# A change to a kernel

A Trainium2 kernel in Tile. Each change is traced through the code before it is run; then its result is given, and at the end why.

## The inputs

From the reference program:

~~~python
D_MODEL = 1024
BATCH = 1
SEQ = 256
DEPTH = 2
D_CONV = D_MODEL // 2
D_POOL = D_MODEL // 2
CONV_K = 31
POOL_WINDOWS = (2, 4, 8, 16)
N_POOL_GROUPS = len(POOL_WINDOWS)
POOL_GROUP = D_POOL // N_POOL_GROUPS
POOL_OUT_GROUP = D_MODEL // N_POOL_GROUPS
N_BRANCHES = 2
D_IN = 2 * D_CONV + D_POOL + N_BRANCHES * D_MODEL
N_EXPERT_GROUPS = 4
EXPERTS_PER_GROUP = 8
N_EXPERTS = N_EXPERT_GROUPS * EXPERTS_PER_GROUP
TOP_K = 2
D_EXPERT = D_MODEL // 4
N_MOD = 6
EPS = 1e-6
kernel_name = "hybrid_conformer_pool_hmoe_adaln"
_drawn_inputs = setup_inputs
def setup_inputs(seed: int = 0) -> dict:
    key = jax.random.key(seed)
    ks = jax.random.split(key, 24)
    f32 = jnp.float32
    nrm = lambda k, shape, scale: (jax.random.normal(k, shape, f32) * scale)
    return {
        "x": nrm(ks[0], (BATCH, SEQ, D_MODEL), 1.0),
        "c": nrm(ks[1], (BATCH, D_MODEL), 1.0),
        "mixer_norm_g": 1.0 + nrm(ks[2], (DEPTH, D_MODEL), 0.05),
        "w_ada": nrm(ks[3], (DEPTH, D_MODEL, N_MOD * D_MODEL), 0.5 * D_MODEL ** -0.5),
        "b_ada": nrm(ks[4], (DEPTH, N_MOD * D_MODEL), 0.02),
        "w_in": nrm(ks[5], (DEPTH, D_MODEL, D_IN), D_MODEL ** -0.5),
        "conv_w": nrm(ks[6], (DEPTH, CONV_K, D_CONV), CONV_K ** -0.5),
        "conv_b": nrm(ks[7], (DEPTH, D_CONV), 0.02),
        "conv_ln_g": 1.0 + nrm(ks[8], (DEPTH, D_CONV), 0.05),
        "conv_ln_b": nrm(ks[9], (DEPTH, D_CONV), 0.02),
        "w_conv_out": nrm(ks[10], (DEPTH, D_CONV, D_MODEL), D_CONV ** -0.5),
        "b_conv_out": nrm(ks[11], (DEPTH, D_MODEL), 0.02),
        "pool_w": nrm(ks[12], (DEPTH, N_POOL_GROUPS, POOL_GROUP, POOL_OUT_GROUP), POOL_GROUP ** -0.5),
        "pool_scale": 1.0 + nrm(ks[13], (DEPTH, D_MODEL), 0.1),
        "w_out": nrm(ks[14], (DEPTH, D_MODEL, D_MODEL), D_MODEL ** -0.5),
        "ffn_norm_g": 1.0 + nrm(ks[15], (DEPTH, D_MODEL), 0.05),
        "w_router_group": nrm(ks[16], (DEPTH, D_MODEL, N_EXPERT_GROUPS), D_MODEL ** -0.5),
        "b_router_group": nrm(ks[17], (DEPTH, N_EXPERT_GROUPS), 0.01),
        "w_router_expert": nrm(ks[18], (DEPTH, D_MODEL, N_EXPERTS), D_MODEL ** -0.5),
        "b_router_expert": nrm(ks[19], (DEPTH, N_EXPERTS), 0.01),
        "w_expert_gate": nrm(ks[20], (DEPTH, N_EXPERTS, D_MODEL, D_EXPERT), D_MODEL ** -0.5),
        "w_expert_up": nrm(ks[21], (DEPTH, N_EXPERTS, D_MODEL, D_EXPERT), D_MODEL ** -0.5),
        "w_expert_down": nrm(ks[22], (DEPTH, N_EXPERTS, D_EXPERT, D_MODEL), D_EXPERT ** -0.5),
        "final_norm_g": 1.0 + nrm(ks[23], (D_MODEL,), 0.05),
    }
def setup_inputs(seed=0):
    import zlib
    import numpy as np
    out = dict(_drawn_inputs(seed))
    spreads = {}
    factors = {'mixer_norm_g': 2.668,
     'conv_b': 5.169,
     'conv_ln_g': 3.905,
     'conv_ln_b': 7.336,
     'b_conv_out': 6.111,
     'b_router_group': 25.222,
     'b_router_expert': 19.291}
    for name, (base, spread) in spreads.items():
        noise = np.random.default_rng([zlib.crc32(name.encode()), seed]).standard_normal(out[name].shape)
        drawn = base * np.exp(spread * noise) if base else spread * noise
        out[name] = __import__('jax').numpy.asarray(drawn.astype(out[name].dtype))
    for name, factor in factors.items():
        out[name] = (out[name] * factor).astype(out[name].dtype)
    return out
~~~

## The kernel

This version passes the check below. Parts that the changes do not touch are left out, as marked.

~~~python
from contextlib import ExitStack
import concourse.bass as bass
import concourse.tile as tile
from concourse import mybir
from concourse._compat import with_exitstack
F32 = mybir.dt.float32
F32R = mybir.dt.float32r
BF = mybir.dt.bfloat16
I32 = mybir.dt.int32
U32 = mybir.dt.uint32
AF = mybir.ActivationFunctionType
OP = mybir.AluOpType
AX = mybir.AxisListType
E = mybir.EngineType
PSUM = bass.MemoryType.PSUM
P = 128
D = 1024
KC = D // P
SEQ = 256
TT = SEQ // P
DEPTH = 2
DCONV = 512
CONV_K = 31
WINDOWS = (2, 4, 8, 16)
NG = 4
EPG = 8
NE = NG * EPG
DE = 256
EPS = 1e-6
CAP = 64
SPC = 256
NCHUNK = SEQ * 2 // SPC
LAST = SEQ * 2 - CAP
RING = 14
SPARE = {"X0": ("mixers", 84), "wh": ("mixers", 84), "hT": ("mixers", 24), "bigA": ("routed", 84), "bigB": ("routed", 84)}
RC = 8 + NE
BIG = 3.0e38
LEAD = 2
START = {0: ((0, 0), 0, 1, 4, 2, 5, 3, 6, 7, (0, 1), (1, 0), (1, 1)),
         1: ((0, 0), (0, 1), 0, 1, 4, 2, 5, 3, 6, 7, (1, 0), (1, 1))}
DIV_DVE = {0, 1, 2, 3}
FILL = (12, 24)
TAPS1, TAPS2 = 7, 6
ON_DVE = {2, 4, 6, 8, 30, 32, 34, 35, 36, 38}
@with_exitstack
def trunk(ctx, tc, x, c, mixer_norm_g, w_ada, b_ada, w_in, conv_w, conv_b, conv_ln_g, conv_ln_b,
          w_conv_out, b_conv_out, pool_w, pool_scale, w_out, ffn_norm_g,
          w_router_group, b_router_group, w_router_expert, b_router_expert,
          w_expert_gate, w_expert_up, w_expert_down, final_norm_g, out):
    nc = tc.nc
    cst = ctx.enter_context(tc.tile_pool(name="cst", bufs=1))
    ring = ctx.enter_context(tc.tile_pool(name="ring", bufs=RING))
    work = ctx.enter_context(tc.tile_pool(name="work", bufs=1))
    two = ctx.enter_context(tc.tile_pool(name="two", bufs=2))
    psA = ctx.enter_context(tc.tile_pool(name="psA", bufs=2, space=PSUM))
    psB = ctx.enter_context(tc.tile_pool(name="psB", bufs=2, space=PSUM))
    psT = ctx.enter_context(tc.tile_pool(name="psT", bufs=1, space=PSUM))
    psD = ctx.enter_context(tc.tile_pool(name="psD", bufs=3, space=PSUM))
    def pa(shape):
        return psA.tile(shape, F32, name="pa", tag="pa")
    def pb(shape):
        return psB.tile(shape, F32, name="pb", tag="pb")
    def pt(shape):
        return psT.tile(shape, F32, name="pt", tag="pt")
    def pd(shape):
        return psD.tile(shape, F32, name="pd", tag="pd")
    stream = []
    tiles = {}
    small = []
    held = {}
    spare = {}
    finished = set()
    state = {"issued": 0, "mixers": -1, "routed": -1}
    def plan(key, src, shape, q=None):
        stream.append((key, src, shape, q))
    def trickle():
        if small:
            dst, src = small.pop(0)
            nc.sync.dma_start(out=dst, in_=src)
    def room(key, q):
        if sum(k not in finished for k in held) < RING:
            held[key] = 1
            return ring.tile([P, 2048], F32, name="wt", tag="wt")
        if q is not None:
            for tag, (when, last) in SPARE.items():
                if state[when] >= key[1] and q < last and spare.get(tag) in (None, *finished):
                    spare[tag] = key
                    return work.tile([P, 2048], F32, name="wx", tag=tag)
    def issue():
        while state["issued"] < len(stream):
            key, src, (a, b), q = stream[state["issued"]]
            t = room(key, q)
            if t is None:
                return
            v = t[:, :a * b].rearrange("p (a b) -> p a b", b=b)
            if isinstance(src, tuple):
                v = v.rearrange("p (i k) h -> p i k h", i=2)
                for i, sr in enumerate(src):
                    nc.sync.dma_start(out=v[:, i], in_=sr)
            else:
                nc.sync.dma_start(out=v, in_=src)
            tiles[key] = v
            state["issued"] += 1
            trickle()
    def need(*keys):
        return [tiles[k] for k in keys]
    def done(key):
        finished.add(key)
        issue()
    def plan_ada(l, m, part=range(4)):
        v = w_ada[l].rearrange("(p k) n -> p k n", k=KC)
        for i in part:
            plan(("ada", l, m, i), v[:, 2 * i:2 * i + 2, m * D:(m + 1) * D], (2, D))
    def plan_in(l, g):
        v = w_in[l].rearrange("(p k) n -> p k n", k=KC)
        for i in range(2):
            if g < 2:
                c = g * 512 + i * 256
                yield ("in", l, g, i), v[:, :, c:c + 256], (KC, 256)
            else:
                yield ("in", l, g, i), v[:, 4 * i:4 * i + 4, g * 512:(g + 1) * 512], (4, 512)
    def plan_out(l):
        for nm, w, n in (("co", w_conv_out, 2), ("wo", w_out, 4)):
            v = w[l].rearrange("(j p) n -> p j n", p=P)
            for i in range(n):
                plan((nm, l, i), v[:, 2 * i:2 * i + 2, :], (2, D))
# ... lines 127 to 145 left out
    late = {l: [(l, 3), (l, 4)] for l in range(DEPTH)}
    post = {0: [(0, 5), (1, 0), (1, 1)], 1: [(1, 5)]}
    for l in range(DEPTH):
        for a in pre[l]:
# ... lines 150 to 162 left out
        plan_out(l)
        for a in post[l]:
            plan_ada(*a)
        for e in range(0, NE, 2):
            plan_pair(l, e)
    cT = cst.tile([P, KC], F32, name="cT")
    nc.scalar.dma_start(out=cT, in_=c[0].rearrange("(p k) -> p k", k=KC))
    xs = cst.tile([P, TT, D], F32, name="xs")
    for tt in range(TT):
        nc.scalar.dma_start(out=xs[:, tt, :], in_=x[0, tt * P:(tt + 1) * P, :])
    idc = cst.tile([P, P + 4], F32, name="idc")
    ident = idc[:, 2:P + 2]
    ones = cst.tile([P, P], F32, name="ones")
    tri = cst.tile([P, P], BF, name="tri")
    onesb = cst.tile([P, P], BF, name="onesb")
    Q = cst.tile([P, 2, P], F32, name="Q")
    jmp = work.tile([P, P], I32, name="jmp", tag="xn")
# ... lines 180 to 187 left out
    io64 = cst.tile([P, NE], F32, name="io64")
    ioq = cst.tile([P, NE // 2, 2], F32, name="ioq")
    iob = cst.tile([P, NE // 2], F32, name="iob")
    iog = cst.tile([P, NG, EPG], F32, name="iog")
    io32 = cst.tile([P, NE], F32, name="io32")
    io256 = cst.tile([P, SPC], F32, name="io256")
# ... lines 194 to 200 left out
    mhalf = cst.tile([P, 2], F32, name="mhalf")
    nc.vector.memset(mhalf, -0.5)
    deps = cst.tile([P, 1], F32, name="deps")
    nc.vector.memset(deps, EPS)
    rc16 = cst.tile([P, 4, 16], F32, name="rc16")
    io16 = cst.tile([P, 16], F32, name="io16")
# ... lines 207 to 211 left out
    cact = cst.tile([P, KC], F32, name="cact")
    cb = cst.tile([P, KC, 32], F32, name="cb")
    nc.scalar.activation(cact, cT, AF.Silu)
    nc.vector.tensor_copy(cb, cact[:, :, None].to_broadcast([P, KC, 32]))
    L = [{} for _ in range(DEPTH)]
    def small_ada(l):
        s = L[l]
        s["bcol"] = cst.tile([P, 6, KC], F32, name=f"bcol{l}")
        small.append((s["bcol"], b_ada[l].rearrange("(m p k) -> p m k", p=P, k=KC)))
        for nm, v in (("mg", mixer_norm_g), ("fg", ffn_norm_g)):
            s[nm] = cst.tile([P, KC], F32, name=f"{nm}{l}")
            small.append((s[nm], v[l].rearrange("(p k) -> p k", k=KC)))
        for nm in ("A1", "B1", "A2", "B2"):
            s[nm] = cst.tile([P, KC], F32, name=f"{nm}{l}")
    def small_mix(l):
        s = L[l]
        rt = work.tile([P, 2 * P + D], F32, name="rows", tag="hT")
# ... lines 229 to 239 left out
        s["wr"] = wr = work.tile([P, KC, RC], F32, name="wr")
# ... lines 241 to 243 left out
        s["br"] = work.tile([P, RC], F32, name="br")
# ... lines 245 to 248 left out
    def vec_cols(l):
        s = L[l]
        p = pt([P, 2, P])
        for i in range(2):
            nc.tensor.transpose(p[:, i, :], s["rows"][:, i, :], ident)
        col = work.tile([P, 152], F32, name="cols")
        nc.vector.tensor_copy(col[:, :124], p[:, 0, :124])
        nc.vector.tensor_copy(col[:, 124:], p[:, 1, :28])
        s["cw"] = col[:, :124].rearrange("p (k j) -> p k j", j=4)
        s["cb"], s["lg"], s["lb"] = (col[:, i:i + 4] for i in (124, 128, 132))
        s["bo"], s["ps"] = (col[:, i:i + 8] for i in (136, 144))
    def halves(v, h):
        return v.rearrange("p (m k) -> p m k", k=KC)[:, :, 4 * h:4 * h + 4]
    pending = []
    def flush(keep=None):
        held = []
        while pending:
            m, f = pending.pop(0)
            if m == keep:
                held.append((m, f))
            else:
                f()
        pending.extend(held)
    def ada_gen(l, m):
        s = L[l]
        row = m in (2, 5)
        ps = pd([P, 512])
        for i in range(4):
            w, = need(("ada", l, m, i))
            for a in range(2):
                for h in range(2):
                    j = 64 * h + 32 * a
                    nc.tensor.matmul(ps[j:j + 32, :], cb[:, 2 * i + a, :], halves(w[:, a, :], h),
                                     start=i == 0, stop=i == 3)
                    yield
            done(("ada", l, m, i))
        part = two.tile([P, 512], F32, name="part", bufs=3)
        nc.scalar.copy(part, ps)
        def bias(eng):
            pv = part.rearrange("p (m k) -> p m k", k=4)
            for h in range(2):
                r = slice(64 * h, 64 * h + 1)
                eng.tensor_tensor(pv[r], pv[r], halves(s["brow"][r], h), op=OP.add)
        if m == 2:
            bias(nc.gpsimd)
        def fin():
            if row:
                if m == 5:
                    bias(nc.vector)
                s["g1" if m == 2 else "g2"] = g = work.tile([P, D], F32, name="gb")
                for h in range(2):
                    p = pd([P, 512])
                    nc.tensor.matmul(p, Q[:, h, :], part, start=True, stop=True)
                    nc.scalar.copy(halves(g, h), p)
                return
            p = (pt if m in (0, 3) else pd)([P, 4, P])
            pk = part.rearrange("p (m k) -> p k m", k=4)
            for k in range(4):
                nc.tensor.transpose(p[:, k, :], pk[:, k, :], ident)
            nm = {0: "B1", 1: "A1", 3: "B2", 4: "A2"}[m]
            nc.vector.tensor_reduce(out=s[nm].rearrange("p (h k) -> p k h", h=2),
                                    in_=p[:, :, ::32].rearrange("p k (h a) -> p k h a", h=2), axis=AX.X, op=OP.add)
            nc.vector.tensor_tensor(s[nm], s[nm], s["bcol"][:, m, :], op=OP.add)
            if nm[0] == "A":
                nc.vector.scalar_tensor_tensor(s[nm], s[nm], 1.0, s["mg" if nm == "A1" else "fg"],
                                               op0=OP.add, op1=OP.mult)
        pending.append((m, fin))
    def square(tt, h, dst, ss):
        hs = slice(h * 512, (h + 1) * 512)
        nc.scalar.activation(dst[:, hs], xs[:, tt, hs], AF.Square, scale=float(D) ** -0.5, accum_out=ss[:, h:h + 1])
    def rms_scale(tt, ss):
        sm = two.tile([P, 1], F32, name="sm")
        nc.vector.scalar_tensor_tensor(sm, ss[:, 0:1], ss[:, 1:2], deps, op0=OP.add, op1=OP.add)
        rs = two.tile([P, 1], F32, name="rs", bufs=4)
        nc.gpsimd.tensor_tensor(rs, sm, mhalf[:, :1], op=OP.pow)
        return rs
    def mm3(o, ah, al, bh, bl, start, stop):
        nc.tensor.matmul(o, ah, bh, start=start, stop=False, skip_group_check=True)
        nc.tensor.matmul(o, ah, bl, start=False, stop=False, skip_group_check=True)
        nc.tensor.matmul(o, al, bh, start=False, stop=stop, skip_group_check=True)
    def mixer(l, mix, norm, g1):
        s = L[l]
        xn, rss = norm
        hT = [work.tile([P, KC, SEQ], F32R, name="hhl", tag=t) for t in ("bigA", "bigB")]
# ... lines 333 to 335 left out
        def transpose_x():
            hps.extend((pa, pb)[kp % 2]([P, 2, SEQ]) for kp in range(4))
            for tt in range(TT):
                v = xn[:, tt, :].rearrange("p (m k) -> p k m", k=KC)
                for k in range(KC):
                    nc.tensor.transpose(hps[k // 2][:, k % 2, tt * P:(tt + 1) * P], v[:, k, :], ident)
        def modulate(kp):
            if kp % 2 == 0:
                st["ft"] = (mix, work)[kp // 2].tile([P, 4, SEQ], F32, name="hf", tag=("acc", "t1")[kp // 2])
            f = st["f", kp] = st["ft"][:, 2 * (kp % 2):2 * (kp % 2) + 2, :]
            for kk in range(2):
                k = 2 * kp + kk
                if kp == 1:
                    nc.scalar.activation(f[:, kk, :], hps[kp][:, kk, :], AF.Identity, bias=s["B1"][:, k:k + 1],
                                         scale=s["A1"][:, k:k + 1])
                else:
                    nc.vector.tensor_scalar(f[:, kk, :], hps[kp][:, kk, :], s["A1"][:, k:k + 1], s["B1"][:, k:k + 1],
                                            op0=OP.mult, op1=OP.add)
        def divide(kp):
            f = st["f", kp]
            ks = slice(2 * kp, 2 * kp + 2)
            nc.scalar.copy(hT[0][:, ks, :], f)
            eng = nc.vector if kp in DIV_DVE else nc.gpsimd
            eng.tensor_tensor(hT[1][:, ks, :], f, hT[0][:, ks, :].bitcast(F32), op=OP.subtract)
        vpad = work.tile([P, 4, 30 + SEQ], F32, name="vpad")
        upad = work.tile([P, 4, 16 + SEQ], F32, name="upad", tag="gb")
# ... lines 362 to 365 left out
        bufs = [tuple(work.tile([P, 2, 1024], F32R, name=nm, tag=tag) for nm, tag in pair)
                for pair in ((("whi0", "wh"), ("wlo0", "wl0")), (("whi1", "xn"), ("wlo1", "wl1")))]
        sp = {}
        def do_split(n, hf):
            if n >= len(seq):
                return
            w = tiles[seq[n]]
            b = w.shape[2] // 2
            if n == 19 and hf == 0:
                bufs.append(tuple(work.tile([P, 2, 1024], F32R, name=nm, tag=tag)
# ... lines 376 to 384 left out
        def mms(n, hf, between=None):
# ... lines 386 to 390 left out
            else:
                if n % 2 == 0 and hf == 0:
                    st["ps"] = [(pa, pb)[bp]([P, 2, SEQ]) for bp in range(2)]
                cols, ks = 2, range(4 * (n % 2), 4 * (n % 2) + 4)
            for c in range(cols):
                o = st["ps"][0][:, hf, :] if n < 4 else st["ps"][hf][:, c, :]
                bank = hf if n < 4 else c
                for k in ks:
                    kk = k - ks[0]
                    cs = slice(c * P, (c + 1) * P)
                    mm3(o, hi[:, kk, cs], lo[:, kk, cs], hT[0][:, k, :], hT[1][:, k, :],
                        k == 0 and bank == 0, k == KC - 1)
                if between and c == 0:
                    between()
        def evac(n):
# ... lines 406 to 423 left out
        def conv(q):
            c = 0 if q < 4 else min(TAPS1 * (q - 4), 26) if q < 8 else 26 + TAPS2 * (q - 8)
            d = 0 if q < 4 else min(TAPS1 * (q - 3), 26) if q < 8 else 26 + TAPS2 * (q - 7)
            for t, j in taps[c:26 if q == 7 else d]:
                src = vpad[:, j, t:t + SEQ]
                w = s["cw"][:, t, j:j + 1]
                if t == 0 and j % 2 == 0:
                    cacc.append(pd([P, 2, SEQ]))
                a = cacc[j // 2][:, j % 2, :]
# ... lines 433 to 438 left out
        def pw_of(i):
            return st["pw"][:, 3:7] if i % 2 else st["pw"][:, 0:4]
        def pool_sum(i):
            if i == 0:
                st["pw"] = work.tile([P, 7, n16], F32, name="pw", tag="hT")
            prev = pw_of(i - 1) if i else upad
            d = 1 << i
            lo = (1, 3, 7, 16)[i]
            nc.gpsimd.tensor_tensor(pw_of(i)[:, i:, lo:], prev[:, i:, lo:], prev[:, i:, lo - d:n16 - d], op=OP.add)
        def pool_mean(i):
            if i == 0:
                st["pooled"] = work.tile([P, 4, SEQ], F32, name="pooled", tag="t1")
            nc.scalar.activation(st["pooled"][:, i, 16:], pw_of(i)[:, i, 32:], AF.Copy, scale=1.0 / WINDOWS[i])
        def pool_diff():
            v = st["pooled"]
            for i in range(4):
                nc.gpsimd.tensor_tensor(v[:, i, :16], pw_of(i)[:, i, 16:32], rc16[:, i, :], op=OP.mult)
            nc.gpsimd.tensor_tensor(v, v, upad[:, :, 16:], op=OP.subtract)
        def pool_out(m2):
            pw = tiles["pw", l]
            p = (pt if m2 % 2 else pd)([P, 2, SEQ])
            for q in range(2):
                nc.tensor.matmul(p[:, q, :], pw[:, m2, q * P:(q + 1) * P], st["pooled"][:, m2, :],
                                 start=True, stop=True)
            for q in range(2):
                m = 2 * m2 + q
                nc.vector.scalar_tensor_tensor(st["mixed"][:, m, :], p[:, q, :], s["ps"][:, m:m + 1],
                                               st["mixed"][:, m, :], op0=OP.mult, op1=OP.mult)
        def total(src):
            t = two.tile([P, 2, SEQ], F32, name="lt", tag="part", bufs=3)
            nc.vector.tensor_tensor(t, src[:, :2, :], src[:, 2:, :], op=OP.add)
            nc.vector.tensor_tensor(t[:, 0, :], t[:, 0, :], t[:, 1, :], op=OP.add)
            return t[:, 0, :]
        def ln_a():
            t = total(acc)
            pm = pd([P, SEQ])
            nc.tensor.matmul(pm, ones, t, start=True, stop=True)
            nc.vector.scalar_tensor_tensor(acc, pm[:, None, :].to_broadcast([P, 4, SEQ]), -1.0 / DCONV, acc,
                                           op0=OP.mult, op1=OP.add)
            sq = work.tile([P, 4, SEQ], F32, name="sq", tag="vpad")
            nc.scalar.activation(sq, acc, AF.Square)
            st["sq"] = total(sq)
        def ln_b():
# ... lines 482 to 485 left out
            ve = two.tile([P, TT], F32, name="ve")
            nc.vector.tensor_scalar(ve, pv, 1.0 / DCONV, EPS, op0=OP.mult, op1=OP.add)
            rs = two.tile([P, TT], F32, name="rs2")
            nc.gpsimd.tensor_tensor(rs, ve, mhalf, op=OP.pow)
            rb = work.tile([P, TT, P], F32, name="rb", tag="vpad")
# ... lines 491 to 493 left out
        def ln_c():
# ... lines 495 to 498 left out
            ah = work.tile([P, 4, SEQ], F32R, name="ah", tag="vpad")
            al = work.tile([P, 4, SEQ], F32R, name="al", tag="t1")
# ... lines 501 to 507 left out
        with tc.manual_schedule(engines={E.PE, E.DVE, E.Activation, E.Pool}):
# ... lines 509 to 516 left out
            sg = work.tile([P, 4, SEQ], F32, name="sg", tag="t1")
            acc = mix.tile([P, 4, SEQ], F32, name="acc")
            for n in range(14):
                if n == 6:
                    st["mixed"] = work.tile([P, 8, SEQ], F32, name="mixed", tag="X0")
                if n == 11:
                    st["ga"] = work.tile([P, 8, SEQ], F32, name="ga", tag="hT")
                for hf in range(2):
                    mms(n, hf, ln_b if (n, hf) == (13, 1) else None)
                    if n == 0 and hf == 1:
                        vec_cols(l)
                    if n == 13:
# ... lines 529 to 536 left out
                    conv(2 * n + hf)
                    if hf == 0 and 7 <= n <= 10:
                        pool_mean(n - 7)
                    do_split(n + 2, hf)
                    if hf == 0 and 6 <= n <= 9:
                        pool_sum(n - 6)
                    if (n, hf) == (10, 1):
# ... lines 544 to 547 left out
                if n % 2:
                    flush(2 if n < 11 else None)
                if n == 0:
                    for _ in g1:
                        pass
                if n == 7 and l + 1 < DEPTH:
                    small_ada(l + 1)
            for _ in lates:
                pass
            mhl = [work.tile([P, 8, SEQ], F32R, name="mhl", tag=t) for t in ("bigA", "bigB")]
            ah, al = st["ah"], st["al"]
            cps = [(pa if q % 2 == 0 else pb)([P, 2, SEQ]) for q in range(4)]
            mt4 = mix.tile([P, 4, SEQ], F32, name="mt4", tag="acc")
            def mixed_a(m2):
                for q in (2 * m2, 2 * m2 + 1):
                    t = mt4[:, q % 4, :]
                    nc.vector.scalar_tensor_tensor(t, cps[q // 2][:, q % 2, :], s["bo"][:, q:q + 1], st["ga"][:, q, :],
                                                   op0=OP.add, op1=OP.mult)
                    nc.gpsimd.tensor_tensor(t, st["mixed"][:, q, :], t, op=OP.add)
            def mixed_b(m2):
                for q in (2 * m2, 2 * m2 + 1):
                    t = mt4[:, q % 4, :]
                    nc.scalar.copy(mhl[0][:, q, :], t)
                    nc.vector.tensor_tensor(mhl[1][:, q, :], t, mhl[0][:, q, :].bitcast(F32), op=OP.subtract)
            for i in range(2):
                for m in range(8):
                    hi, lo = sp[14 + i, m // 4]
                    ms = slice(m % 4 * P, (m % 4 + 1) * P)
                    for jj in range(2):
                        j = 2 * i + jj
                        mm3(cps[m // 2][:, m % 2, :], hi[:, jj, ms], lo[:, jj, ms], ah[:, j, :], al[:, j, :],
                            j == 0 and m % 2 == 0, j == 3)
                    if i == 1 and m % 2:
                        mixed_a(m // 2)
                        if m > 1:
# ... lines 583 to 585 left out
                if i == 0:
                    flush()
            ps = [[pd([P, 512]), pd([P, 512])], [pd([P, 512]), pt([P, 512])]]
            def out_mm(i, tt, hs=range(2)):
                ts = slice(tt * P, (tt + 1) * P)
                for h in hs:
                    hi, lo = sp[16 + i, h]
                    for mm in range(2):
                        m = 2 * i + mm
                        mm3(ps[tt][h], mhl[0][:, m, ts], mhl[1][:, m, ts], hi[:, mm, :], lo[:, mm, :], m == 0, m == 7)
            def out_add(tt, hs=range(2)):
                for h in hs:
                    hs = slice(h * 512, (h + 1) * 512)
                    t = two.tile([P, 512], F32, name="ot", tag="part", bufs=3)
                    nc.vector.tensor_tensor(t, ps[tt][h], s["g1"][:, hs], op=OP.mult)
                    nc.vector.tensor_tensor(xs[:, tt, hs], xs[:, tt, hs], t, op=OP.add)
# ... lines 602 to 610 left out
            router_prep(l)
        return out_mm, out_add
    def router_prep(l):
        s = L[l]
        b2 = work.tile([P, KC, RC], F32, name="b2", tag="t1")
        nc.vector.tensor_tensor(b2, s["wr"], s["B2"][:, :, None].to_broadcast([P, KC, RC]), op=OP.mult)
        b2s = two.tile([P, RC], F32, name="b2s", bufs=1)
        nc.vector.tensor_reduce(out=b2s, in_=b2.rearrange("p k e -> p e k"), axis=AX.X, op=OP.add)
        p = pd([P, RC])
        nc.tensor.matmul(p, ones, b2s, start=True, stop=True)
        s["lb2"] = work.tile([P, RC], F32, name="lb2")
        nc.vector.tensor_tensor(s["lb2"], p, s["br"], op=OP.add)
        nc.vector.tensor_tensor(s["wr"], s["wr"], s["A2"][:, :, None].to_broadcast([P, KC, RC]), op=OP.mult)
    def route(l, moe, out_mm, out_add):
        s = L[l]
        xT = work.tile([P, KC, SEQ], F32, name="xT", tag="wl1")
        xhl = [work.tile([P, TT, D], F32R, name="xhl", tag=t) for t in ("bigA", "bigB")]
        scr = work.tile([P, TT, D], F32, name="scr", tag="xn")
        rtile = work.tile([P, 4 * (30 + SEQ)], F32, name="rtile", tag="vpad")
        rtop = [0]
        def rt(name, shape, dt=F32):
            n = 1
            for d in shape[1:]:
                n *= d
            w = n // 2 if dt == BF else n
            v = rtile[:, rtop[0]:rtop[0] + w]
            rtop[0] += w
            if dt != F32:
                v = v.bitcast(dt)
            return v.rearrange(*{2: ("p a -> p a",), 3: ("p (a b) -> p a b",), 4: ("p (a b c) -> p a b c",)}[len(shape)],
                               **dict(zip("abc"[:len(shape) - 2], shape[1:-1])))
        lg = rt("lg", [P, TT, RC])
        gm = rt("gm", [P, TT, 8])
        gx = rt("gx", [P, TT, 8], U32)
        gi = rt("gi", [P, TT])
        pen = rt("pen", [P, TT, NE])
        lm = rt("lm", [P, TT, NE])
        em = rt("em", [P, TT, 8])
        ex = rt("ex", [P, TT, 8], U32)
        ei = rt("ei", [P, TT, 2])
        O = rt("O", [P, TT, 2, NE])
        O12 = rt("O12", [P, TT, NE], BF)
        L12 = rt("L12", [P, TT, NE], BF)
        ov = rt("ov", [P, TT, NE])
        px = rt("px", [P, TT, NE])
        po = rt("po", [P, TT, 2, NE])
        pk = rt("pk", [P, TT, 2])
        code = rt("code", [P, 2, TT, 2])
        so = rt("so", [P, NE])
        si = rt("si", [P, NE], I32)
        G2 = work.tile([P, 2, TT, SPC], F32R, name="G2", tag="t1")
        rss = []
        gens = [ada_gen(*a) for a in post[l]]
        def fill(n):
            while n and gens:
                if next(gens[0], 0) == 0:
                    gens.pop(0)
                else:
                    n -= 1
        sss = [two.tile([P, 2], F32, name="ss") for _ in range(TT)]
        tps, rps = {}, {}
        def trans(tt):
            v = xs[:, tt, :].rearrange("p (m k) -> p k m", k=KC)
            tps[tt] = [pa([P, 4, P]), pb([P, 4, P])]
            for h in range(2):
                for kk in range(4):
                    nc.tensor.transpose(tps[tt][h][:, kk, :], v[:, 4 * h + kk, :], ident)
        def evac(tt):
            ts = slice(tt * P, (tt + 1) * P)
            nc.scalar.copy(xT[:, :4, ts], tps[tt][0])
            nc.vector.tensor_copy(xT[:, 4:, ts], tps[tt][1])
        def split(tt, h):
            hs = slice(4 * h, 4 * h + 4)
            x = xs[:, tt, :].rearrange("p (m k) -> p k m", k=KC)[:, hs]
            hi, lo = (t[:, tt, :].rearrange("p (k m) -> p k m", k=KC)[:, hs] for t in xhl)
            return x, hi, lo
        def xn_hi(tt, h):
            x, hi, _ = split(tt, h)
            if tt and h:
                nc.vector.tensor_scalar(hi, x, rss[tt], None, op0=OP.mult)
            else:
                nc.scalar.activation(hi, x, AF.Identity, scale=rss[tt])
        def xn_lo(tt, h):
            x, hi, lo = split(tt, h)
            nc.vector.scalar_tensor_tensor(lo, x, rss[tt], hi.bitcast(F32), op0=OP.mult, op1=OP.subtract)
        def router(tt):
            p = rps[tt] = pa([P, RC])
            for k in range(KC):
                nc.tensor.matmul(p, xT[:, k, tt * P:(tt + 1) * P], s["wr"][:, k, :], start=k == 0, stop=k == KC - 1)
        def topk_a(tt):
            p = rps[tt]
            nc.vector.scalar_tensor_tensor(lg[:, tt, :], p, rss[tt], s["lb2"], op0=OP.mult, op1=OP.add)
            nc.vector.max(out=gm[:, tt, :], in_=lg[:, tt, :EPG])
            nc.vector.max_index(out=gx[:, tt, :], in_max=gm[:, tt, :], in_values=lg[:, tt, :EPG])
            nc.vector.tensor_copy(gi[:, tt:tt + 1], gx[:, tt, 0:1])
            nc.vector.tensor_scalar(pen[:, tt, :], iog.rearrange("p g e -> p (g e)"), gi[:, tt:tt + 1], -BIG,
                                    op0=OP.not_equal, op1=OP.mult)
        def topk_b(tt):
            nc.vector.tensor_tensor(lm[:, tt, :], lg[:, tt, EPG:], pen[:, tt, :], op=OP.add)
            nc.vector.max(out=em[:, tt, :], in_=lm[:, tt, :])
            nc.vector.max_index(out=ex[:, tt, :], in_max=em[:, tt, :], in_values=lm[:, tt, :])
            nc.vector.tensor_copy(ei[:, tt, :], ex[:, tt, 0:2])
            nc.vector.tensor_tensor(O[:, tt], io32[:, None, :].to_broadcast([P, 2, NE]),
                                    ei[:, tt, :, None].to_broadcast([P, 2, NE]), op=OP.is_equal)
            nc.vector.tensor_tensor(O12[:, tt, :], O[:, tt, 0], O[:, tt, 1], op=OP.add)
            nc.vector.tensor_scalar(pen[:, tt, :], io32, ei[:, tt, 0:1], None, op0=OP.is_gt)
            nc.vector.scalar_tensor_tensor(L12[:, tt, :], io32, ei[:, tt, 1:2], pen[:, tt, :], op0=OP.is_gt, op1=OP.add)
        def count():
            p = r["rp"] = pb([P, 4, NE])
            mm = []
            for tt in range(TT):
                mm += [(tt, onesb, L12[:, t2, :]) for t2 in range(TT)]
                mm += [(tt, onesb, O12[:, t2, :]) for t2 in range(tt)]
                mm.append((tt, tri, O12[:, tt, :]))
            mm += [(2, onesb, L12[:, t2, :]) for t2 in range(TT)]
            mm += [(3, onesb, O12[:, t2, :]) for t2 in range(TT)]
            for i, (q, a, b) in enumerate(mm):
                nc.tensor.matmul(p[:, q, :], a, b, start=i == 0, stop=i == len(mm) - 1, skip_group_check=True)
        def pick(dst, src):
            nc.vector.tensor_tensor(po, O, src[:, :, None, :].to_broadcast([P, TT, 2, NE]), op=OP.mult)
            nc.vector.tensor_reduce(out=dst, in_=po, axis=AX.X, op=OP.add)
        def place():
            pick(pk, r["rp"][:, :TT, :])
            for ch in range(NCHUNK):
                if ch:
                    nc.vector.tensor_scalar(pk, pk, float(-SPC), None, op0=OP.add)
                for tt in range(TT):
                    onehot(G2[:, ch], tt, pk[:, tt, :])
        def windows():
            nc.vector.tensor_scalar(so, r["rp"][:, 2, :], float(LAST), None, op0=OP.min)
            nc.vector.tensor_copy(si, so)
            cm = rt("cm", [P, 1])
            nc.vector.tensor_reduce(out=cm, in_=r["rp"][:, 3, :], axis=AX.X, op=OP.max)
            r["fl"] = rt("fl", [P, 1], I32)
            nc.vector.tensor_scalar(r["fl"], cm, float(CAP), None, op0=OP.is_gt)
        def codes():
            lim = pen[:, 0, :]
            nc.vector.tensor_scalar(lim, r["rp"][:, 2, :], float(CAP), None, op0=OP.add)
            nc.vector.tensor_tensor(ov, r["rp"][:, :TT, :], lim[:, None, :].to_broadcast([P, TT, NE]), op=OP.is_ge)
            nc.vector.scalar_tensor_tensor(px, ov, 4096.0, r["rp"][:, :TT, :], op0=OP.mult, op1=OP.add)
            nc.vector.tensor_tensor(px, px, so[:, None, :].to_broadcast([P, TT, NE]), op=OP.subtract)
            for i, t in enumerate((io64, ioq.rearrange("p a b -> p (a b)"))):
                cd = pen
                nc.vector.tensor_tensor(cd, px, t[:, None, :].to_broadcast([P, TT, NE]), op=OP.add)
                pick(code[:, i], cd)
        XTp = [work.tile([P, KC // 2, NCHUNK * SPC], F32, name="XTp", tag=f"wl{h}") for h in range(2)]
        def gather(h):
            for z in range(4):
                kp, ch = 2 * h + z % 2, z // 2
                p = ((pa, pa, pd, pb), (pd, pd, pa, pa))[h][z]([P, 2, SPC])
                for kk in range(2):
                    k = 2 * kp + kk
                    for tt in range(TT):
                        for q in range(2):
                            nc.tensor.matmul(p[:, kk, :], xhl[q][:, tt, k * P:(k + 1) * P], G2[:, ch, tt, :],
                                             start=kk + tt + q == 0, stop=tt + q == 2, skip_group_check=True)
                for kk in range(2):
                    k = 2 * kp + kk
                    dst = XTp[h][:, k % 4, ch * SPC:(ch + 1) * SPC]
                    if kp % 2:
                        nc.scalar.activation(dst, p[:, kk, :], AF.Identity, bias=s["B2"][:, k:k + 1],
                                             scale=s["A2"][:, k:k + 1])
                    else:
                        nc.vector.tensor_scalar(dst, p[:, kk, :], s["A2"][:, k:k + 1], s["B2"][:, k:k + 1],
                                                op0=OP.mult, op1=OP.add)
        r = dict(XTp=XTp, rss=rss, lg=lg, lm=lm, gm=gm, em=em, O=O, ov=ov, po=po, code=code, si=si, rt=rt, fill=fill)
        out_mm(2, 0)
        out_mm(3, 0)
        out_add(0)
        out_mm(2, 1)
        for h in range(2):
            square(0, h, scr[:, 0, :], sss[0])
        trans(0)
        rss.append(rms_scale(0, sss[0]))
        evac(0)
        xn_hi(0, 0)
        xn_hi(0, 1)
        out_mm(3, 1, [0])
        out_add(1, [0])
        router(0)
        topk_a(0)
        square(1, 0, scr[:, 1, :], sss[1])
        out_mm(3, 1, [1])
        state["mixers"] = l
        issue()
        s["brow"] = work.tile([P, D], F32, name="brow", tag="ra")
        for z in (0, 64):
            nc.gpsimd.dma_start(out=s["brow"][z:z + 1, :], in_=b_ada[l:l + 1, 5 * D:6 * D])
        out_add(1, [1])
        xn_lo(0, 0)
        square(1, 1, scr[:, 1, :], sss[1])
        rss.append(rms_scale(1, sss[1]))
        xn_lo(0, 1)
        fill(6)
        trans(1)
        evac(1)
        xn_hi(1, 0)
        xn_hi(1, 1)
        topk_b(0)
        fill(3)
        router(1)
        topk_a(1)
        topk_b(1)
        xn_lo(1, 0)
        fill(FILL[0])
        count()
        place()
        fill(FILL[1])
        xn_lo(1, 1)
        windows()
        gather(0)
        gather(1)
        state["routed"] = l
        issue()
        codes()
        return r
        return r
    def onehot(G, tt, sl):
        nc.vector.tensor_scalar(G[:, tt, :], io256, sl[:, 0:1], None, op0=OP.is_equal)
        nc.vector.scalar_tensor_tensor(G[:, tt, :], io256, sl[:, 1:2], G[:, tt, :].bitcast(F32),
                                       op0=OP.is_equal, op1=OP.add)
    def softmax(l, r):
        rt, O, lg, gm, lm, em = (r[k] for k in ("rt", "O", "lg", "gm", "lm", "em"))
        ge = rt("ge", [P, TT, NG])
        nc.vector.tensor_tensor(ge, lg[:, :, :NG], gm[:, :, 0:1].to_broadcast([P, TT, NG]), op=OP.subtract)
        em2 = rt("em2", [P, TT, NE])
        nc.vector.tensor_tensor(em2, lm, em[:, :, 0:1].to_broadcast([P, TT, NE]), op=OP.subtract)
        pe = rt("pe", [P, TT, 2])
        nc.vector.tensor_tensor(pe, em[:, :, 0:2], em[:, :, 0:1].to_broadcast([P, TT, 2]), op=OP.subtract)
        for t in (ge, em2, pe):
            nc.scalar.activation(t, t, AF.Exp)
        dm = rt("dm", [P, 1])
        nc.scalar.activation(dm, pe[:, 0, 0:1], AF.Silu)
        r.update(ge=ge, em2=em2, pe=pe)
    def weights(l, r, at=None):
        rt, O, ge, em2, pe = (r[k] for k in ("rt", "O", "ge", "em2", "pe"))
        if at is not None:
            top = [0]
            def rt(name, shape):
                n = 1
                for d in shape[1:]:
                    n *= d
                v = at[:, top[0]:top[0] + n]
                top[0] += n
                return v.rearrange("p (a b) -> p a b", b=shape[2]) if len(shape) == 3 else v.rearrange(
                    "p (a b c) -> p a b c", b=shape[2], c=shape[3])
        pg = rt("pg", [P, TT, 1])
        nc.vector.tensor_reduce(out=pg, in_=ge, axis=AX.X, op=OP.add)
        nc.vector.reciprocal(pg, pg)
        es = rt("es", [P, TT, 1])
        nc.vector.tensor_reduce(out=es, in_=em2, axis=AX.X, op=OP.add)
        nc.vector.reciprocal(es, es)
        pn = rt("pn", [P, TT, 2])
        nc.vector.tensor_tensor(pn, pe, es.to_broadcast([P, TT, 2]), op=OP.mult)
        dn = rt("dn", [P, TT, 1])
        nc.vector.tensor_tensor(dn, pn[:, :, 0:1], pn[:, :, 1:2], op=OP.add)
        nc.vector.reciprocal(dn, dn)
        nc.vector.tensor_tensor(pn, pn, pg.to_broadcast([P, TT, 2]), op=OP.mult)
        wt = rt("wt", [P, TT, 2])
        nc.vector.tensor_tensor(wt, pn, dn.to_broadcast([P, TT, 2]), op=OP.mult)
        cw = r["po"]
        nc.vector.tensor_tensor(cw, O, wt[:, :, :, None].to_broadcast([P, TT, 2, NE]), op=OP.mult)
        r["cw"] = cw
        if at is None:
            r["wb"] = wb = rt("wb", [P, TT, 2, NE // 2])
            nc.vector.tensor_tensor(wb, cw[:, :, :, ::2], cw[:, :, :, 1::2], op=OP.add)
    def spread(r):
        code = r["code"]
        rq = two.tile([P, TT, 2, P], F32, name="rq", tag="part", bufs=3)
        dg = two.tile([P, TT, 2, P], F32, name="dg", tag="part", bufs=3)
# ... lines 881 to 893 left out
        r["ur"] = work.tile([P, 2, TT, P], F32, name="ur")
        nc.scalar.copy(r["ur"], pu.rearrange("p t i c -> p i t c"))
    def overflow(l, r, moe):
        s = L[l]
        eng = [E.PE, E.Activation, E.DVE, E.Pool]
        flag = nc.values_load(r["fl"][0:1, 0:1], engines=eng, min_val=0, max_val=1)
        with (tc.If(flag > 0, label="ov0") if l == 0 else tc.If(flag > 0)):
            xo = work.tile([P, 2, D], F32, name="xo", tag="xn")
            xn = xo[:, 0].rearrange("p (k m) -> p k m", k=KC)
            hT = xo[:, 1].rearrange("p (k t) -> p k t", k=KC)
            wsp = r["XTW"][1].rearrange("p a c -> p (a c)")
            weights(l, r, two.tile([P, 512], F32, name="wsc", tag="part", bufs=3))
            wov = r["lm"]
            nc.vector.tensor_tensor(wov, r["cw"][:, :, 0], r["cw"][:, :, 1], op=OP.add)
            nc.vector.tensor_tensor(wov, r["ov"], wov, op=OP.mult)
            for tt in range(TT):
                nc.scalar.activation(xn, xs[:, tt, :].rearrange("p (m k) -> p k m", k=KC), AF.Identity,
                                     scale=r["rss"][tt])
                for h in range(2):
                    p = pa([P, 4, P])
                    for kk in range(4):
                        nc.tensor.transpose(p[:, kk, :], xn[:, 4 * h + kk, :], ident)
                    for kk in range(4):
                        k = 4 * h + kk
                        nc.vector.tensor_scalar(hT[:, k, :], p[:, kk, :], s["A2"][:, k:k + 1], s["B2"][:, k:k + 1],
                                                op0=OP.mult, op1=OP.add)
                for e in range(NE):
                    p = pa([P, 2, DE])
                    for i, wsrc in enumerate((w_expert_gate, w_expert_up)):
                        wv = wsrc[l, e].rearrange("(p k) h -> p k h", k=KC)
                        for h in range(2):
                            w = wsp.rearrange("p (k h) -> p k h", h=DE)
                            nc.gpsimd.dma_start(out=w, in_=wv[:, 4 * h:4 * h + 4, :])
                            for kk in range(4):
                                k = 4 * h + kk
                                nc.tensor.matmul(p[:, i, :], hT[:, k, :], w[:, kk, :], start=k == 0, stop=k == KC - 1)
                    sl = moe.tile([P, DE], F32, name="sl")
                    nc.scalar.activation(sl, p[:, 0, :], AF.Silu)
                    ac = sl
                    nc.vector.scalar_tensor_tensor(ac, sl, wov[:, tt, e:e + 1], p[:, 1, :], op0=OP.mult, op1=OP.mult)
                    q = pt([P, 2, P])
                    for h in range(2):
                        nc.tensor.transpose(q[:, h, :], ac[:, h * P:(h + 1) * P], ident)
                    aT = moe.tile([P, 2, P], F32, name="aT")
                    nc.vector.tensor_copy(aT, q)
                    o = [pd([P, 512]) for _ in range(2)]
                    for h in range(2):
                        nc.gpsimd.dma_start(out=wsp, in_=w_expert_down[l, e].rearrange("(j p) n -> p j n", p=P)[:, h])
                        for n in range(2):
                            nc.tensor.matmul(o[n], aT[:, h, :], wsp[:, n * 512:(n + 1) * 512], start=h == 0, stop=h == 1)
                    for n in range(2):
                        ns = slice(n * 512, (n + 1) * 512)
                        t = two.tile([P, 512], F32, name="ot", tag="part", bufs=3)
                        nc.vector.tensor_tensor(t, o[n], s["g2"][:, ns], op=OP.mult)
                        nc.vector.tensor_tensor(xs[:, tt, ns], xs[:, tt, ns], t, op=OP.add)
    def experts(l, r, moe):
# ... lines 950 to 952 left out
        XTW = r["XTW"] = [work.tile([P, KC, 2 * CAP], F32, name="XTW", tag=t) for t in ("t1", "ra")]
        regs = {}
        def window(b, hs=range(2)):
            if b >= nb:
                return
            for h in hs:
                for j in range(2):
                    e = 2 * b + j
                    if h == hs[0]:
                        regs[e] = nc.values_load(r["si"][0:1, e:e + 1], engines=[E.Activation], min_val=0, max_val=LAST)
                    nc.scalar.copy(XTW[b % 2][:, 4 * h:4 * h + 4, CAP * j:CAP * j + CAP],
                                   r["XTp"][h][:, :, bass.ds(regs[e], CAP)])
        def prep(b):
            if b >= nb:
                return
            g = GTs[b] = moe.tile([P, TT, P], F32R, name="GT", bufs=2)
            u = r["ur"]
            nc.vector.tensor_scalar(g, u[:, 0], iob[:, b:b + 1], None, op0=OP.is_equal)
            nc.vector.scalar_tensor_tensor(g, u[:, 1], iob[:, b:b + 1], g.bitcast(F32), op0=OP.is_equal, op1=OP.add)
        def scatter(b, part):
            if b < 0:
                return
            h, tt = divmod(part, 2)
            hs = slice(h * 512, (h + 1) * 512)
            o = outs[part] = (pa if part < 2 else pd)([P, 512])
            nc.tensor.matmul(o, GTs[b][:, tt, :], ys[b][0][:, hs], start=True, stop=False)
            nc.tensor.matmul(o, GTs[b][:, tt, :], ys[b][1][:, hs], start=False, stop=True)
        def add(b, part):
            if b < 0:
                return
            h, tt = divmod(part, 2)
            hs = slice(h * 512, (h + 1) * 512)
            nc.vector.tensor_tensor(xs[:, tt, hs], xs[:, tt, hs], outs.pop(part), op=OP.add)
# ... lines 986 to 998 left out
        def gain(b, n):
            y = downs["y", n] = two.tile([P, 512], F32, name="y", tag="part", bufs=3)
            nc.vector.tensor_tensor(y, downs.pop(n), s["g2"][:, n * 512:(n + 1) * 512], op=OP.mult)
            nc.scalar.copy(ys[b][0][:, n * 512:(n + 1) * 512], y)
        def rest(b, n):
            yh, yl = (v[:, n * 512:(n + 1) * 512] for v in ys[b])
            nc.vector.tensor_tensor(yl, downs.pop(("y", n)), yh.bitcast(F32), op=OP.subtract)
        outs, downs = {}, {}
        aTs = {}
        def blocks():
          with tc.manual_schedule(engines={E.PE, E.DVE, E.Activation}):
            for b in range(nb):
                p = pb([P, 2, DE])
                XT = XTW[b % 2]
# ... lines 1013 to 1024 left out
                sl = moe.tile([P, DE], F32, name="sl", bufs=1)
# ... lines 1026 to 1033 left out
                aTs[b] = moe.tile([P, 2, P], F32, name="aT", bufs=1)
                nc.vector.tensor_copy(aTs[b], q)
                scatter(b - 1, 3)
                window(b + 1)
                for part in range(1, 4):
                    add(b - 1, part)
                yhl = work.tile([P, 2, D], F32R, name="yhl", tag="xn")
                ys[b] = (yhl[:, 0, :], yhl[:, 1, :])
                if b == nb - 1:
                    break
                for n in range(2):
                    down(b, n)
                gain(b, 0)
                prep(b + 1)
                rest(b, 0)
                gain(b, 1)
                rest(b, 1)
                for j in range(2):
                    done(("ed", l, 2 * b + j))
                if b == 5 and l + 1 < DEPTH:
                    small_mix(l + 1)
                if l + 1 == DEPTH and b in (5, 9):
                    final_gain(b)
          with tc.manual_schedule(engines={E.PE, E.DVE, E.Activation, E.Pool}):
            b = nb - 1
            xn = work.tile([P, TT, D], F32, name="xn", tag="X0")
            sss = [two.tile([P, 2], F32, name="ss") for _ in range(TT)]
            rss = []
            for n in range(2):
                down(b, n)
                done(("ed", l, 2 * b + n))
            gain(b, 0)
            rest(b, 0)
            gain(b, 1)
            scatter(b, 0)
            scatter(b, 1)
            add(b, 0)
            rest(b, 1)
            add(b, 1)
            for tt in range(TT):
                square(tt, 0, xn[:, tt, :], sss[tt])
            for tt in range(TT):
                scatter(b, 2 + tt)
                add(b, 2 + tt)
            for tt in range(TT):
                if l + 1 == DEPTH:
                    nc.gpsimd.tensor_tensor(xn[:, tt, :512], xs[:, tt, :512], fin_g["b"][:, :512], op=OP.mult)
                square(tt, 1, xn[:, tt, :], sss[tt])
            for tt in range(TT):
                rss.append(rms_scale(tt, sss[tt]))
            if l + 1 == DEPTH:
                finish(xn, rss)
          return xn, rss
        window(0)
        softmax(l, r)
        r["fill"](100)
        flush()
        overflow(l, r, moe)
        weights(l, r)
        return blocks
    fin_g = {}
    def final_gain(b):
        if b == 5:
            fz = work.tile([P, 2, D], F32, name="fz", tag="hT")
            fin_g["row"], fin_g["b"] = fz[:, 0, :], fz[:, 1, :]
            nc.gpsimd.memset(fin_g["row"], 0.0)
            nc.scalar.dma_start(out=fin_g["row"][0:1, :], in_=final_norm_g.rearrange("(a n) -> a n", a=1))
        else:
            for h in range(2):
                p = pd([P, 512])
                nc.tensor.matmul(p, Q[:, 0, :], fin_g["row"][:, h * 512:(h + 1) * 512], start=True, stop=True)
                nc.scalar.copy(fin_g["b"][:, h * 512:(h + 1) * 512], p)
    def finish(xn, rss):
        h0, h1 = slice(0, 512), slice(512, 1024)
        for tt in range(TT):
            nc.scalar.activation(xn[:, tt, h0], xn[:, tt, h0], AF.Identity, scale=rss[tt])
            nc.vector.scalar_tensor_tensor(xn[:, tt, h1], xs[:, tt, h1], rss[tt], fin_g["b"][:, h1],
                                           op0=OP.mult, op1=OP.mult)
            for hs in (h0, h1):
                nc.sync.dma_start(out=out[0, tt * P:(tt + 1) * P, hs], in_=xn[:, tt, hs])
    tc.mark_branch_hint_location("ov0", hint="LikelyTaken", engines=(E.PE, E.DVE, E.Activation))
    small_ada(0)
    small_mix(0)
    issue()
    xn = work.tile([P, TT, D], F32, name="xn", tag="X0")
    rss = []
    for tt in range(TT):
        ss = two.tile([P, 2], F32, name="ss")
        for h in range(2):
            square(tt, h, xn[:, tt, :], ss)
        rss.append(rms_scale(tt, ss))
    norm = xn, rss
    for l in range(DEPTH):
        for a in pre[l]:
            for _ in ada_gen(*a):
                pass
            flush()
        g1 = ada_gen(l, 2)
        for _ in range(4 * lead[l]):
            next(g1)
        with tc.tile_pool(name=f"mix{l}", bufs=1) as mix:
            outs = mixer(l, mix, norm, g1)
        with tc.tile_pool(name=f"moe{l}", bufs=1) as moe:
            with tc.manual_schedule(engines={E.PE, E.DVE, E.Activation, E.Pool}):
                r = route(l, moe, *outs)
                blocks = experts(l, r, moe)
            norm = blocks()
_INS = ['x', 'c', 'mixer_norm_g', 'w_ada', 'b_ada', 'w_in', 'conv_w', 'conv_b', 'conv_ln_g', 'conv_ln_b',
        'w_conv_out', 'b_conv_out', 'pool_w', 'pool_scale', 'w_out', 'ffn_norm_g',
        'w_router_group', 'b_router_group', 'w_router_expert', 'b_router_expert',
        'w_expert_gate', 'w_expert_up', 'w_expert_down', 'final_norm_g']
_OUTS = [((1, SEQ, D), 'float32')]
def kernel(**inputs):
# ... lines 1147 to 1151 left out
    for name in _INS:
        a = _np.ascontiguousarray(inputs[name])
        arrays[f"in_{name}_dram"] = a
        args.append(nc.dram_tensor(f"in_{name}_dram", a.shape, mybir.dt.from_np(a.dtype), kind="ExternalInput").ap())
    for i, (shape, dtype) in enumerate(_OUTS):
        dt = mybir.dt.from_np(_np.dtype(dtype))
        args.append(nc.dram_tensor(f"out_{i}_dram", shape, dt, kind="ExternalOutput").ap())
# ... lines 1159 to 1163 left out
~~~

## The check

Each version is built for the chip and then run in the instruction-level simulator with its race detector on. The run must end, and the outputs must be finite and agree with the reference within bounds. A version can fail by a data race, a semaphore race, a deadlock, NaN or inf, wrong values, a read of memory that it has not written, or a refusal by the build. The simulator fills memory that was never written with NaN and refuses most reads of bytes that still belong to an earlier tile. Tile gives a tile its slot at its first write; tiles of one tag take their slots in the order in which the code first writes them, while other ready work may be reordered; a deadlock over slots is found when the kernel is built.

## Change 1, to the kernel above

~~~diff
--- before.py
+++ after.py
@@ -819,6 +819,7 @@
         xn_lo(1, 1)
         windows()
         gather(0)
+        flush()
         gather(1)
         state["routed"] = l
         issue()
@@ -1086,9 +1087,9 @@
           return xn, rss
         window(0)
         softmax(l, r)
+        overflow(l, r, moe)
         r["fill"](100)
         flush()
-        overflow(l, r, moe)
         weights(l, r)
         return blocks
     fin_g = {}
~~~

### Trace

1. The diff, hunk by hunk.
- Hunk 1 adds `flush()` in `route` between `gather(0)` and `gather(1)`. It runs the pending `fin` closures earlier. These touch PSUM tags `pd` and `pt`, the `part` slots (bufs=3), the `gb` tile, and `B1` of the next layer.
- Hunk 2 moves `overflow(l, r, moe)` ahead of `r["fill"](100)` and `flush()`. It touches `s["g2"]`, `part` (`wsc`, `ot`), `pa`, `pt`, `pd`, `xs` and `XTW[1]`.

2. Does `s["g2"]` exist when `overflow` is traced? `overflow` reads `nc.vector.tensor_tensor(t, o[n], s["g2"][:, ns], op=OP.mult)`. The name is set only in `fin`: `s["g1" if m == 2 else "g2"] = g = work.tile([P, D], F32, name="gb")`. That `fin` must be pending at the new `flush()`.
- `gens = [ada_gen(*a) for a in post[l]]`, with `(l, 5)` first in both layers.
- Each generator yields 4 x 2 x 2 = 16 times. The 17th `next` runs the tail and `pending.append((m, fin))`.
- A bare `yield` gives None and `None == 0` is false, so `n` drops by one. Exhaustion returns 0 and pops without a decrement.
- The calls are `fill(6)`, `fill(3)`, `fill(12)`, `fill(24)`, total 45. After 9 yields, `fill(12)` takes 7 more and then exhausts `(l, 5)`.

So `g2` is allocated and written, both `halves(g, h)`, at the new `flush()`.

3. Layer 0, what else is pending? The last 5 steps of `fill(12)` go to `(1, 0)`. `fill(24)` gives 11 to finish it, pops it, and gives 13 to `(1, 1)`. Pending are (0,5) and (1,0). Generator (1,1) stands at yield 13, in i=3, with its `ps = pd([P, 512])` written and unread. Its reader is `nc.scalar.copy(part, ps)`, reached only by `r["fill"](100)`. In layer 1 the list is empty after `fill(12)`, so nothing is held.

4. `pd` slots at the new flush, layer 0, three slots. `ps` of (1,1) holds one. `gather(0)` uses `(pa, pa, pd, pb)`, one `pd` tile freed by its own evacuation. `fin` of (0,5) takes two `pd` tiles, each read at once by `nc.scalar.copy(halves(g, h), p)`. `gather(1)` takes two more, each freed by its own readers. One held plus two rotating fits. `fin` of (1,0) uses `pt`, whose last printed tile `ps[1][1]` was read by `out_add(1, [1])`.

5. Are the inputs of the earlier `fin` ready? `brow` rows 0 and 64 are loaded earlier in `route`, and `bias` reads only those. `bcol` of layer 1 is queued by `small_ada(l + 1)` at n == 7 of the mixer, and `trickle` issues one entry per weight load. Many `done` calls follow, including those of the ada generators. The other tile of tag `gb`, `g1`, has its last reader in `out_add(1, [1])`, before the flush. `B1` of layer 1 is a separate `cst` tile.

6. Hunk 2, layer 0: a live PSUM tile across the `If`. Before the change `fill(100)` and `flush()` closed every ada tile ahead of the block. Now `ps` of (1,1) has 13 matmuls before the `If`, and 3 matmuls plus the copy after it. The block is scheduled as one unit and `tc.manual_schedule` keeps the written order on PE and Activation, so nothing outside runs within it and that slot is not released until the block is over. Inside, `o = [pd([P, 512]) for _ in range(2)]` needs two slots.
- e=0: h=0 writes `o[0]` and `o[1]`, h=1 accumulates, and both are read by the `g2` multiply.
- e=1, e=16 and e=31, for both tt: the pair is reused after those readers.

The need is 1 + 2 = 3, equal to `bufs=3`. A slot comes from the free pool, so the held one is skipped, with no margin left.

7. Can matmuls in the block spoil the open group? The Trainium skill, PSUM — Partial Sum Buffer, states that a first matmul clears written-bits only in its own bank and quadrants. Live tiles have separate banks, so the remaining `start=False` matmuls of (1,1) still add. Its four groups sit at j = 0, 32, 64, 96, one quadrant each.

8. `part` slots in the block. Both pending `part` tiles were consumed by the new flush, and the one of (1,1) is created after the block. Inside, `wsc` plus `ot` tiles rotate within 3 slots.

9. Weights and readers. `("ada", 1, 1, 3)` stays in its ring slot until `done`, now after the block. `overflow` loads through `wsp` on gpsimd and asks no ring slot. `A1` of layer 1 is written at the second `flush()`, ahead of the next mixer. `weights(l, r)` still follows `overflow` and rewrites `cw`. The lines of `spread` and the start of `experts` are left out.

10. Weighing. The missing-name fault is closed by step 2. The riskiest new access is the open `pd` tile of (1,1) held across the `If`. It is closed by `psD` with `bufs=3` against the two tiles of `o`. A slot deadlock at build is the next most likely result. The forecast is a pass.

Verdict before the run: it passes the check (chance of passing: 66 in 100).

### Result

The version deadlocked.

~~~text
DeadlockException: Deadlock detected!
Tile vpad_6637 (needed by I-6639, InstMemset from kernel.py::362) is waiting for a slot of tag 'vpad' (without tag= or offset=, a tile's tag is its name) of pool 'work' (bufs=1); all of that tag's slots are held by rtile_1684.
Tile upad_6638 (needed by I-6640, InstMemset from kernel.py::363) is waiting for a slot of tag 'gb' of pool 'work' (bufs=1); all of that tag's slots are held by gb_2004.
Tile pd_2185 (needed by I-2122, BassTileConditionalBlock from kernel.py::901) is waiting for a slot of tag 'pd' (without tag= or offset=, a tile's tag is its name) of pool 'psD' (bufs=3); only 1 of that tag's slots is held (by pd_1930), but this control-flow block can't start until as many are free as its body uses.
Tile wt_4969 (needed by I-4970, InstDMACopy from kernel.py::99) is waiting for a slot of tag 'wt' (without tag= or offset=, a tile's tag is its name) of pool 'ring' (bufs=14); all of that tag's slots are held by wt_1590, wt_1808, wt_1836, wt_1866, wt_1873, wt_1883, wt_1913, wt_1919, wt_1925, wt_1935, wt_1942, wt_1949, wt_4930, wt_4966.
Tile wx_5063 (needed by I-5064, InstDMACopy from kernel.py::101) is waiting for a slot of tag 'hT' of pool 'work' (bufs=1); all of that tag's slots are held by wx_1788.
Tile wx_5269 (needed by I-5270, InstDMACopy from kernel.py::101) is waiting for a slot of tag 'bigA' of pool 'work' (bufs=1); all of that tag's slots are held by wx_2062.
Tile wx_5271 (needed by I-5272, InstDMACopy from kernel.py::99) is waiting for a slot of tag 'bigB' of pool 'work' (bufs=1); all of that tag's slots are held by wx_2064.
Tile wx_5300 (needed by I-5301, InstDMACopy from kernel.py::101) is waiting for a slot of tag 'X0' of pool 'work' (bufs=1); all of that tag's slots are held by wx_4980.
Tile wx_5372 (needed by I-5373, InstDMACopy from kernel.py::101) is waiting for a slot of tag 'wh' of pool 'work' (bufs=1); all of that tag's slots are held by wx_4983.
[cut]
~~~

## Trying a fix

The message says that the block at line 901, `tc.If(flag > 0)`, waits for `pd` slots of `psD` (bufs=3). Only `pd_1930` is held, but the block needs all that its body uses free before it starts, so two are too few. The fills 6 + 3 + 12 + 24 supply 45 of layer 0's 48 yields. Generator (1,1) stops at yield 13 with `ps` open. Its last three matmuls and `nc.scalar.copy(part, ps)` are in `r["fill"](100)`, which hunk 2's moved `overflow(l, r, moe)` line now precedes inside the `tc.manual_schedule` region, where PE and Activation keep the written order, so each waits for the other. The other printed waits likely follow; the message is cut. A repair can close every generator before the block. Running only `fill` earlier would leave its `part` tile pending across it. A longer `FILL[1]` keeps both hunks, and the new `flush()` drains everything.

~~~diff
--- before.py
+++ after.py
@@ -40,5 +40,5 @@
          1: ((0, 0), (0, 1), 0, 1, 4, 2, 5, 3, 6, 7, (1, 0), (1, 1))}
 DIV_DVE = {0, 1, 2, 3}
-FILL = (12, 24)
+FILL = (12, 28)
 TAPS1, TAPS2 = 7, 6
 ON_DVE = {2, 4, 6, 8, 30, 32, 34, 35, 36, 38}
~~~

After 21 yields, 27 remain; 28 also runs the last generator's tail. No `pd` or `part` tile then crosses the block. The pending `part` tiles number three, equal to bufs=3, and `gather(0)` takes none. The early `A1` needs `bcol` and `mg`, queued well before. The last ada weight finishes sooner, which shifts expert weights between ring and spare slots by one; left-out lines leave some risk there. Layer 1 is unchanged, its generator ending in `fill(12)`. Chance of passing: 85 in 100.

The patched version passed the check.

The run confirms that closing all generators before the block ends the deadlock; the patched version was not run on a chip. This is a cure: no open `pd` tile crosses the `If`. It gives up postponing the last ada steps past the block, since `r["fill"](100)` and the `flush()` after `overflow` now find nothing to do in either layer. The remark about shifted expert weights rests partly on left-out lines.

## Why change 1 failed

The deciding rule comes from the message: for a tag whose tiles its body makes itself, a control-flow block starts only when as many slots are free as its body uses, at most all of that tag's. The body's `o` line makes 2×32×2 = 128 `pd` tiles in 64 pairs, and two free slots were refused, so the block asks for all three, whatever the peak live number is. The original kernel was protected by `r["fill"](100)` standing before `overflow`. The builder's slot allocation objects.

On a chip. The build stops while the instructions are being ordered, so no program exists and nothing reaches a chip.

The trace in hindsight. Step 6 found the right tile and closed it wrongly: "The need is 1 + 2 = 3, equal to `bufs=3`. A slot comes from the free pool, so the held one is skipped". It assumed that a conditional block needs only as many slots as are live at once in its body. This was not checked, although the same step noted that the block is one unit and that the margin was zero. Step 10 repeated the closure and ranked the deadlock second.

The fill counts in steps 2 and 3 recount correctly, and the patched version rests on them: 27 yields were left before `fill(FILL[1])`, and 28 covers them and the last tail. Step 5 calls `g1` "The other tile of tag `gb`"; `upad` carries that tag too, which does not bear on the cause.

To carry over. When a change moves a `tc.If` block ahead of code that finishes earlier work, list every tile written before the block and last read after it. If the body makes at least as many tiles of one tag as the tag has slots, count its need as all of those slots, not as the peak live number.
